# A change to a kernel

A Trainium2 kernel in raw Bass for eight cores. Each change is traced through the code before it is run; then its result is given, and at the end why.

## The inputs

From the reference program:

~~~python
D_MODEL = 1024
BATCH = 1
SEQ = 2048
DEPTH = 1
MIX_WIDTH = D_MODEL
CONV_WIDTH = MIX_WIDTH // 2
SSM_WIDTH = MIX_WIDTH - CONV_WIDTH
CONV_KERNEL = 31
SSM_GROUP = 16
SSM_GROUPS = SSM_WIDTH // SSM_GROUP
SSM_STATE = 64
IN_COLS = 2 * CONV_WIDTH + SSM_WIDTH
FFN_HIDDEN = ((8 * D_MODEL + 3 * 256 - 1) // (3 * 256)) * 256
DT_MIN = 1e-3
DT_MAX = 1e-1
NORM_EPS = 1e-6
kernel_name = "hybrid_conformer_s5_parallel_encoder"
_drawn_inputs = setup_inputs
def setup_inputs(seed: int = 0) -> dict:
    key = jax.random.key(seed)
    ks = jax.random.split(key, 24)
    f32 = jnp.float32
    L2 = (DEPTH, 2)
    def nrm(k, shape, scale):
        return jax.random.normal(k, shape, f32) * scale
    def gain(k, shape):
        return 1.0 + 0.05 * jax.random.normal(k, shape, f32)
    n_idx = jnp.arange(SSM_STATE, dtype=f32)
    a_im_base = jnp.broadcast_to(math.pi * n_idx, L2 + (SSM_GROUPS, SSM_STATE))
    return {
        "x": jax.random.normal(ks[0], (BATCH, SEQ, D_MODEL), f32),
        "mix_norm_pre": gain(ks[1], (DEPTH, D_MODEL)),
        "mix_norm_post": gain(ks[2], (DEPTH, D_MODEL)),
        "w_in": nrm(ks[3], (DEPTH, D_MODEL, IN_COLS), D_MODEL ** -0.5),
        "conv_dw_w": nrm(ks[4], (DEPTH, CONV_KERNEL, CONV_WIDTH), CONV_KERNEL ** -0.5),
        "conv_dw_b": nrm(ks[5], (DEPTH, CONV_WIDTH), 0.02),
        "conv_ln_g": gain(ks[6], (DEPTH, CONV_WIDTH)),
        "conv_ln_b": nrm(ks[7], (DEPTH, CONV_WIDTH), 0.02),
        "ssm_a_re": -0.5 + 0.01 * jax.random.normal(ks[8], L2 + (SSM_GROUPS, SSM_STATE), f32),
        "ssm_a_im": a_im_base + 0.01 * jax.random.normal(ks[9], L2 + (SSM_GROUPS, SSM_STATE), f32),
        "ssm_log_dt": jax.random.uniform(ks[10], L2 + (SSM_GROUPS,), f32, math.log(DT_MIN), math.log(DT_MAX)),
        "ssm_b_re": nrm(ks[11], L2 + (SSM_GROUPS, SSM_STATE, SSM_GROUP), (2 * SSM_GROUP) ** -0.5),
        "ssm_b_im": nrm(ks[12], L2 + (SSM_GROUPS, SSM_STATE, SSM_GROUP), (2 * SSM_GROUP) ** -0.5),
        "ssm_c_re": nrm(ks[13], L2 + (SSM_GROUPS, SSM_GROUP, SSM_STATE), (2 * SSM_STATE) ** -0.5),
        "ssm_c_im": nrm(ks[14], L2 + (SSM_GROUPS, SSM_GROUP, SSM_STATE), (2 * SSM_STATE) ** -0.5),
        "ssm_d": nrm(ks[15], (DEPTH, SSM_WIDTH), 1.0),
        "ssm_glu_w": nrm(ks[16], (DEPTH, SSM_WIDTH, SSM_WIDTH), SSM_WIDTH ** -0.5),
        "ssm_glu_b": nrm(ks[17], (DEPTH, SSM_WIDTH), 0.02),
        "w_out": nrm(ks[18], (DEPTH, MIX_WIDTH, D_MODEL), MIX_WIDTH ** -0.5),
        "ffn_norm_pre": gain(ks[19], (DEPTH, D_MODEL)),
        "ffn_norm_post": gain(ks[20], (DEPTH, D_MODEL)),
        "ffn_w_gate": nrm(ks[21], (DEPTH, D_MODEL, FFN_HIDDEN), D_MODEL ** -0.5),
        "ffn_w_up": nrm(ks[22], (DEPTH, D_MODEL, FFN_HIDDEN), D_MODEL ** -0.5),
        "ffn_w_down": nrm(ks[23], (DEPTH, FFN_HIDDEN, D_MODEL), FFN_HIDDEN ** -0.5),
    }
def setup_inputs(seed=0):
    import zlib
    import numpy as np
    out = dict(_drawn_inputs(seed))
    spreads = {}
    factors = {'conv_ln_b': 4.017,
     'ssm_a_re': 200.0,
     'ssm_glu_b': 8.0,
     'ssm_a_im': 34.608,
     'ssm_log_dt': 37.296,
     'ssm_b_re': 48.248,
     'ssm_b_im': 48.28,
     'ssm_c_re': 47.488,
     'ssm_c_im': 48.432}
    for name, (base, spread) in spreads.items():
        noise = np.random.default_rng([zlib.crc32(name.encode()), seed]).standard_normal(out[name].shape)
        drawn = base * np.exp(spread * noise) if base else spread * noise
        out[name] = __import__('jax').numpy.asarray(drawn.astype(out[name].dtype))
    for name, factor in factors.items():
        out[name] = (out[name] * factor).astype(out[name].dtype)
    return out
~~~

## The kernel

This version passes the check below. Parts that the changes do not touch are left out, as marked.

~~~python
import math
from contextlib import ExitStack
import concourse.bass as bass
from concourse import mybir
F32 = mybir.dt.float32
F32R = mybir.dt.float32r
I32 = mybir.dt.int32
ALU = mybir.AluOpType
ACT = mybir.ActivationFunctionType
P = 128
CORES = 8
EPS = 1e-6
MAGIC = 12582912.0
GROUPS, GROUP = 32, 16
CONV_TAPS = 31
CH = 8
GQ = 8
# ... lines 18 to 24 stand in the diff
SH, SPAN, SLOTS = 4, 284, 3
E_AT = (12, 15, 18, 21)
ROUND_AT = {22: 0, 23: 1, 24: 2, 25: 3, 26: 4, 28: 5, 30: 6}
ROWS_AT = (7, 8, 9, 11, 12, 13, 14, 15, 16, 18, 19, 21, 22, 23, 24, 25)
BC_AT = (9, 15, 23, 27)
WARM, WARM_X1 = 10, 9
HALF, HSIN, HABS, HCOS = 6, 7, 8, 18
SMALL = [("a_re", GROUPS), ("a_im", GROUPS), ("log_dt", GROUPS), ("mix_norm_pre", 8), ("ffn_norm_pre", 8),
         ("conv_ln_g", 4), ("conv_ln_b", 4), ("ssm_glu_b", 4), ("conv_dw_b", 4), ("carry_mask", CORES - 1),
         ("conv_dw_w", P)]
N_SMALL = sum(w for _, w in SMALL)
def hybrid_encoder(nc, t):
# ... lines 37 to 39 left out
    TOK, D = x_own.shape
    KD = D // P
# ... lines 42 to 44 left out
    G, H = GROUPS, GROUP
    NP_ = P // 2
    T = x_rows.shape[0]
    NC = T // CH
    OC = TOK // CH
    RC = NC - OC
    NSUP = RC // SUP
# ... lines 52 to 58 left out
    QUARTERS = G // GQ
    XPB = KD // 2
    STEPS = NBLK * KD
    BC = UB // CH
    PAIR = 2 * BC
    ROUNDS = NBLK // 2 * G // GR
    UNITS = ROUNDS // 2
    assert CH * H == P and 2 * NP_ == P and OC == SUP and NSUP == CORES - 1 and KD == 8 and NT == 2
    W_U, W_VG, W_GLU, W_OUT_C, W_OUT_S = 0, 4, 12, 14, 18
# ... lines 68 to 73 left out
        return nc.dram_tensor(name, shape, F32, kind="Internal").ap()
    u_d = scratch("u_scratch", [NBLK, G, H, CH, BC])
    t_d = scratch("t_scratch", [QUARTERS, H, 2 * CH, GQ * H])
    with ExitStack() as ctx:
        def sb(name, shape, dt=F32, scope=ctx):
            return scope.enter_context(nc.sbuf_tensor(name, shape, dt))
        def sem(name):
            return ctx.enter_context(nc.semaphore(name))
        def sems(name, n):
            return [sem(f"{name}{i}") for i in range(n)]
        def over(*layouts):
            made, sizes = [], []
            for layout in layouts:
                size = 0
                with ExitStack() as scope:
                    for name, shape, *dt in layout:
                        made.append(scope.enter_context(nc.sbuf_tensor(name, shape, *(dt or [F32]))))
                        size += -(-math.prod(shape[1:]) // 8) * 8
                sizes.append(size)
            sb("under_" + layouts[0][0][0], [P, max(sizes)])
            return made
# ... lines 95 to 101 left out
        at = 0
# ... lines 103 to 124 left out
        act_t = sb("act_t", [P, 2, TOK], F32, fscope)
        x1_diag = sb("x1_diag", [P, NT, P], F32, fscope)
        tmp = sb("tmp", [P, NT, D], F32, fscope)
        fscope.close()
        ef = sb("ef", [P, 2, G, P])
        f_sb, gg_odd, ccq = over([("f_sb", [P, 2, 2 * GQ, P])],
                                 [("gg_odd", [P, 2, GQ, H, CH]), ("ccq", [P, 2, G, 2, H])])
        dd, rstd_bc, rstd_diag, turned, lf, l0, taps, m_sb = over(
            [("dd", [H, G, H]), ("rstd_bc", [P, UB]), ("rstd_diag", [P, 4, P]), ("turned", [P, 2, P]),
             ("lf", [P, QUARTERS, 2, GQ, H]), ("l0", [H, QUARTERS, GQ, H])],
            [("taps", [P, CT, STRIDES * SH, LANES])],
            [("m_sb", [P, G, P])])
# ... lines 137 to 157 stand in the diff
            [("gg_even", [P, 2, GQ, H, CH]), ("bb", [P, 2, G, H]), ("pe", [P, 2, G, CH])],
            [("s_sb", [P, 2, 2, GQ, PAIR])],
            [("z_tok", [P, G // GR, P])])
        gg = lambda q: (gg_even, gg_odd)[q % 2]
        u_sb = sb("u_sb", [P, 2, GQ, PAIR])
        rows, x_cols, cin, cv, sig = over([("rows", [P, 2, D])], [("x_cols", [P, KD, CIN])],
                                          [("cin", [P, CT, CIN]), ("cv", [P, CT, TOK]), ("sig", [P, 2, CIN])])
        x_hi, x_lo, power_tmp, bi_t, _, u_st, t_hi, t_lo, cols, x_y = over(
            [("x_hi", [P, XR, UB], F32R), ("x_lo", [P, XR, UB], F32R),
             ("power_tmp", [P, 2, P]), ("bi_t", [P, 2, G, OC // RUN - 1]), ("beside_t", [P, 64]), ("u_st", [P, CT, UB])],
            [("t_hi", [P, KD, TOK], F32R), ("t_lo", [P, KD, TOK], F32R)],
            [("cols", [P, KD, CIN]), ("x_y", [P, 2, G, OC])])
# ... lines 170 to 194 left out
        def freed(n):
            kind, i = stream[n]
            step = 2 * i + 1
# ... lines 198 to 216 left out
        def weights_of_u_used(kk):
            step = STEPS - KD + 2 * kk + 1
            return x_used[step % XR], step // XR + 1
        def st_evacs(r, ri):
            early = min(r, ROUNDS // 2)
            return 8 * early + 4 * (r - early) + (ri + 1) * (4 if r < ROUNDS // 2 else 2)
        block = ctx.enter_context(nc.Block())
        @block.sync
        def _(sp):
            def store_u(b):
                for m in range(CT):
                    sp.wait_ge(s["u_evac"], CT * b + m + 1)
                    sp.dma_start(u_d[b, m * GQ:(m + 1) * GQ].rearrange("g h j c -> (g h) (j c)"), u_st[:, m, :])\
                        .then_inc(s["u_stored"], 16)
            def load_u(unit):
                pair, q = divmod(unit, QUARTERS)
                sp.wait_ge(s["u_stored"], 16 * CT * 2 * (pair + 1))
                if unit >= 2:
                    sp.wait_ge(s["st_ready"], 4 * (unit - 1))
                for half in range(2):
                    sp.dma_start(u_sb[:, unit % 2, :, half * BC:(half + 1) * BC],
# ... lines 238 to 243 stand in the diff
                sp.wait_ge(s["lf_done"], QUARTERS)
                for q in range(QUARTERS):
                    sp.dma_start(t_d[q, :, CH - 1:2 * CH - 1], lf[:, q, 1].rearrange("p g h -> p (g h)"))\
                        .then_inc(s["t_stored"], 16)
                sp.wait_ge(s["t_stored"], 16 * QUARTERS)
                for q in range(QUARTERS):
                    sp.dma_start(t_d[q, :, 0:CH], lf[:, q, 0].rearrange("p g h -> p (g h)"))\
                        .then_inc(s["t_placed"], 16)
            def store_lag0():
                sp.wait_ge(s["l_evac"], 1)
                sp.wait_ge(s["t_placed"], 16 * QUARTERS)
                for q in range(QUARTERS):
                    sp.dma_start(t_d[q, :, CH - 1], l0[:, q].rearrange("p g n -> p (g n)"))\
                        .then_inc(s["lag0_stored"], 16)
            def load_toeplitz(q):
                sp.wait_ge(s["lag0_stored"], 16 * QUARTERS)
                if q:
                    sp.wait_ge(s["m_laid"], q)
                else:
                    sp.wait_ge(s["own_normed"], KD)
# ... lines 264 to 266 left out
            def shift_columns(c):
                sp.wait_ge(s["c_done"], c + 1)
                if c >= SLOTS:
                    sp.wait_ge(s["conv_pe"], c - SLOTS + 1)
# ... lines 271 to 275 left out
            def load_residual():
                sp.wait_ge(s["scanned"], QUARTERS)
                for n in range(NT):
                    sp.dma_start(xb[:, n, :], x_own[n * P:(n + 1) * P, :]).then_inc(s["xb_landed"], 16)
                sp.wait_ge(s["xy_laid"], 2 * QUARTERS)
                for gain, n in ((gp_mix, "mix_norm_post"), (gp_ffn, "ffn_norm_post")):
                    sp.dma_start(gain[:], t[n][0].partition_broadcast(P)).then_inc(s["gp_in"], 16)
            load = lambda to, of: sp.dma_start(to, of).then_inc(s["consts_in"], 16)
            def load_w(kk):
                sp.dma_start(w_s[:, kk, :], w_units[W_U + kk]).then_inc(w_landed[kk], 16)
            def load_out_c(k):
                slot = out_slot(k)
                sp.wait_ge(*weights_of_u_used(slot))
                sp.dma_start(w_c[:, slot, :], w_units[W_OUT_C + k]).then_inc(c_landed[k], 16)
            def load_out_s(k):
                slot = out_slot(k)
                sp.wait_ge(s["conv_pe"], CT)
                sp.dma_start(w_s[:, slot, :], w_units[W_OUT_S + k]).then_inc(w_landed[slot], 16)
# ... lines 294 to 308 left out
            sp.dma_start(w_s[:, 0, 0:UB], w_units[W_U][:, 0:UB]).then_inc(s["w_first"], 16)
            sp.dma_start(raw[:, 0, 0:UB], x_units[0][:, 0:UB]).then_inc(s["x_first"], 16)
            sp.dma_start(w_s[:, 0, UB:D], w_units[W_U][:, UB:D]).then_inc(w_landed[0], 16)
            for n, (kind, i) in enumerate(stream):
                units = x_units if kind == "x" else w_units
                if n >= RAW:
                    sp.wait_ge(*freed(n - RAW))
                if n == 0:
                    sp.dma_start(raw[:, n, UB:D], units[i][:, UB:D]).then_inc(raw_landed[n], 16)
                else:
                    sp.dma_start(raw[:, n % RAW, :], units[i]).then_inc(raw_landed[n % RAW], 16)
                for piece in beside.get((kind, i), ()):
                    piece()
            for n in range(2 * NT):
                cols = slice(n % 2 * 512, (n % 2 + 1) * 512)
                sp.wait_ge(s["rows_added"], 2 * NT + n + 1)
                sp.dma_start(out[n // 2 * P:(n // 2 + 1) * P, cols], xb[:, n // 2, cols]).then_inc(s["out_stored"], 16)
            sp.wait_ge(s["out_stored"], 32 * NT)
        def gg_product(engine, q, o, n, c):
            qg = slice(GQ * q, GQ * q + GQ)
            shape = [P, GQ, H, CH]
            return engine.tensor_tensor(o, pe[:, n, qg, :].unsqueeze(2).broadcast_to(shape),
                                        bb[:, c, qg, :].unsqueeze(3).broadcast_to(shape), ALU.mult)
        whole = slice(0, P)
        def step(engine, link_, cur, prev, level, gs, o, b1, b2, shape):
            pr = qr_t[:, level:level + 1, gs]
            pi = qi_t[:, level, :, gs]
            if len(shape) == 4:
                pr, pi = pr.unsqueeze(3), pi.unsqueeze(3)
            link_(engine.tensor_tensor(b1, prev, pr.broadcast_to(shape), ALU.mult), False)
            link_(engine.tensor_tensor(b2, prev[:, ::-1], pi.broadcast_to(shape), ALU.mult))
# ... lines 340 to 375 stand in the diff
            engine.tensor_tensor(w_lo[:, i % RING, :], raw[:, n % RAW, :], w_hi[:, i % RING, :].bitcast(F32),
                                 ALU.subtract).then_inc(split_done[i % RING], 1)
        def f_part(engine, link_, q, part, scratch):
            qg = slice(GQ * q, GQ * q + GQ)
            shape = [P, GQ, H, CH]
            place_, g0 = f_at[q]
            pa = lambda n: pf[:, n, qg, :].unsqueeze(2).broadcast_to(shape)
            co = lambda n: cc[:, n, qg, :].unsqueeze(3).broadcast_to(shape)
            ri, k = divmod(part, 3)
            o = place_[:, ri, g0:g0 + GQ, :].rearrange("p g (h j) -> p g h j", j=CH)
            if k == 0:
                link_(engine.tensor_tensor(o, pa(0), co((0, 2)[ri]), ALU.mult))
            elif k == 1:
                link_(engine.tensor_tensor(scratch, pa(1), co((1, 0)[ri]), ALU.mult))
            else:
                link_(engine.tensor_tensor(o, o, scratch, ALU.subtract))
        @block.gpsimd
        def _(pool):
# ... lines 394 to 406 left out
            for half, d in ((slice(0, NP_), 0), (slice(NP_, P), 1)):
                pool.tensor_copy(ccq[half, 0, :, d], cc[half, 0]).then_inc(s["cq_ready"], 1)
                pool.tensor_copy(ccq[half, 1, :, d], cc[half, 2]).then_inc(s["cq_ready"], 1)
            pool.tensor_tensor(dd[:], dd[:], ident[0:H, 0:H].unsqueeze(1).broadcast_to([H, G, H]), ALU.mult)\
# ... lines 411 to 413 left out
                chained[0] += 1
                ins.then_inc(s["pool_chain"], 1)
                pool.wait_ge(s["pool_chain"], chained[0])
            def copy(o, a):
                chain(pool.tensor_copy(o, a))
            def negated(o, a):
# ... lines 420 to 427 stand in the diff
                chain(pool.tensor_tensor(out_re, p1, p2, ALU.subtract))
                product(p1, ar, bi)
                product(p2, ai, br)
                chain(pool.tensor_tensor(out_im, p1, p2, ALU.add))
            def powers_for_f():
# ... lines 433 to 483 stand in the diff
                    for parts, slots, at in ((fwd, slice(0, NSUP), 0), (bwd, slice(4, NSUP), 0), (bwd, slice(0, 4), 3)):
                        n = slots.stop - slots.start
                        of_sup = mask[parts, slots].unsqueeze(1).broadcast_to([NP_, G, n])
                        product(to[parts, :, at:at + n], of[parts, :, slots], of_sup)
                copy(ci_t[:, 1], ci_t[:, 0])
                negated(ci_t[:, 0], ci_t[:, 0])
# ... lines 490 to 498 stand in the diff
            pool.wait_ge(s["lane_ready"], 1)
            pool.wait_ge(s["lag0_stored"], 16 * QUARTERS)
            pool.wait_ge(s["u_evac"], CT * NBLK)
            shape = [P, STRIDES * SH, LANES]
            for c in range(CT):
                pool.tensor_tensor(taps[:, c], conv_w[:, c].unsqueeze(2).broadcast_to(shape),
                                   lane[:].unsqueeze(1).broadcast_to(shape), ALU.mult).then_inc(s["taps_laid"], 1)
            pool.wait_ge(s["mean_copied"], 1)
            for k in range(CT):
                pool.tensor_tensor(cv[:, k, :], cv[:, k, :], ln_mean, ALU.subtract).then_inc(s["dev_done"], 1)
# ... lines 509 to 518 left out
        def _(act):
            def scale_w(n):
# ... lines 521 to 525 left out
                act.activation(w_hi[:, i, cols], w_s[:, i, cols], ACT.Copy).then_inc(whi_done[i], 1)
            def split_hi(i):
# ... lines 528 to 530 left out
                act.activation(w_hi[:, i % RING, :], raw[:, n % RAW, :], ACT.Copy).then_inc(whi_done[i % RING], 1)
            def x_hi_step(n):
                at = place["x", n // 2]
                act.wait_ge(raw_landed[at % RAW], 16 * (at // RAW + 1))
# ... lines 535 to 552 left out
            def copy_bc(i):
# ... lines 554 to 556 left out
                act.activation(rstd_bc[:], ps[:, 4, :], ACT.Copy).then_inc(s["bc_copied"], 1)
            def evacuate_u(b, tiles=range(CT)):
                if b:
                    act.wait_ge(s["u_stored"], 16 * CT * b)
                for m in tiles:
                    if m < CT - 1:
                        act.wait_ge(s["u_ready"], (CT - 1) * b + m + 1)
                    else:
                        step = KD * b + KD - 1
                        act.wait_ge(x_used[step % XR], step // XR + 1)
                    act.activation(u_st[:, m, :], ps[:, m, :], ACT.Copy).then_inc(s["u_raw"], 1)
            def evacuate_e(q):
                for r in range(4):
                    act.wait_ge(s["et_ready"], 4 * q + r + 1)
                    g0 = GQ * q + 4 * (r % 2)
                    act.activation(ef[:, r // 2, g0:g0 + 4, :], ps[:, 6 + r % 2, :].rearrange("p (g n) -> p g n", g=4),
                                   ACT.Copy).then_inc(s["e_evac"], 1)
# ... lines 574 to 579 left out
            def lay_responses(q):
                act.wait_ge(s["lt_ready"], q + 1)
                act.activation(lf[:, q].rearrange("p f g h -> p g f h"),
                               ps[:, 5, 2 * P:4 * P].rearrange("p (g f h) -> p g f h", g=GQ, f=2), ACT.Copy)\
                    .then_inc(s["lf_done"], 1)
            def evacuate_states(r):
                unit = r // 2
                if r == 0:
                    act.wait_ge(s["l_ready"], QUARTERS)
                    act.wait_ge(s["et_ready"], 4 * QUARTERS)
                if unit >= 2:
                    act.wait_ge(s["folded"], unit - 1)
                gs = slice(GR * (r % 2), GR * (r % 2) + GR)
                g_own = slice(GR * r, GR * r + GR)
                first = OC if r < ROUNDS // 2 else 0
# ... lines 595 to 605 stand in the diff
                        act.activation(sw[NP_:P, ri, g_own, OC:0:-1], v[NP_:P, :, 0:OC], ACT.Copy)\
                            .then_inc(s["st_evac"], 1)
            def sines():
                act.wait_ge(s["angle_ready"], 1)
                act.activation(pv[:, HSIN], pv[:, HALF], ACT.Sin).then_inc(s["trig_ready"], 1)
                act.activation(pv[:, HABS], pv[:, HALF], ACT.Abs).then_inc(s["act_chain"], 1)
                act.wait_ge(s["act_chain"], 1)
                act.activation(pv[:, HCOS], pv[:, HABS], ACT.Sin, bias=halfpi[:, 0:1], scale=-1.0)\
# ... lines 614 to 657 left out
            def lay_m(q):
# ... lines 659 to 661 left out
                act.activation(m_sb[:, GQ * q:GQ * q + GQ, :].rearrange("p g (h j) -> p g h j", j=CH),
                               m_in[:].rearrange("p j (g h) -> p g h j", g=GQ), ACT.Copy).then_inc(s["m_laid"], 1)
# ... lines 664 to 667 left out
            def lay_xy(q):
                gs = slice(GQ * q, GQ * q + GQ)
                act.wait_ge(s["scanned"], q + 1)
                act.activation(x_y[0:NP_, :, gs, :], sw[0:NP_, :, gs, 0:OC], ACT.Copy).then_inc(s["xy_laid"], 1)
                act.activation(x_y[NP_:P, :, gs, :], sw[NP_:P, :, gs, OC - 1::-1], ACT.Copy).then_inc(s["xy_laid"], 1)
# ... lines 673 to 688 left out
            act.activation(ln_mean, ps[:, 0, 0:TOK], ACT.Copy).then_inc(s["mean_copied"], 1)
# ... lines 690 to 710 left out
            for half in range(2):
                act.wait_ge(s["y_ready"], half + 1)
# ... lines 713 to 715 left out
            act.activation(z_by_j[:, 0:CH // 2], ps[:, 6, :].rearrange("p (j k c) -> p j k c", j=CH // 2, k=CT),
                           ACT.Copy).then_inc(s["z_placed"], 1)
# ... lines 718 to 769 left out
        def _(v):
            made = [0]
            def link(ins, wait=True):
                made[0] += 1
                ins.then_inc(s["dve_chain"], 1)
                if wait:
                    v.wait_ge(s["dve_chain"], made[0])
# ... lines 777 to 785 left out
            def cmul(out_re, out_im, ar, ai, br, bi, shape):
                n = math.prod(shape[1:])
                pat = {2: "p (a) -> p a", 3: "p (a b) -> p a b"}[len(shape)]
                sizes = dict(zip("ab", shape[1:]))
                p1 = g1[:, 0:n].rearrange(pat, **sizes)
                p2 = g2[:, 0:n].rearrange(pat, **sizes)
                tt(p1, ar, br, ALU.mult)
                tt(p2, ai, bi, ALU.mult)
                tt(out_re, p1, p2, ALU.subtract)
                tt(p1, ar, bi, ALU.mult)
                tt(p2, ai, br, ALU.mult)
                tt(out_im, p1, p2, ALU.add)
            def low_x(n):
                at = place["x", n // 2] % RAW
                v.wait_ge(x_hi_done[n % XR], (n - KD) // XR + 1)
                v.tensor_tensor(x_lo[:, n % XR, :], raw[:, at, n % 2 * UB:(n % 2 + 1) * UB],
                                x_hi[:, n % XR, :].bitcast(F32), ALU.subtract).then_inc(x_lo_done[n % XR], 1)
            def low_w(n):
# ... lines 804 to 806 left out
                v.tensor_tensor(w_lo[:, i, cols], w_s[:, i, cols], w_hi[:, i, cols].bitcast(F32),
                                ALU.subtract).then_inc(split_done[i], 1)
# ... lines 809 to 823 left out
            dt_, xr, th, em, pow2, kk_, hs, c1, sn, ar1, ai, den, qr, qi, t1_, ar = (pv[:, n] for n in
                (0, 1, 2, 3, 4, 5, HSIN, 9, 10, 11, 12, 13, 14, 15, 16, 17))
            lr, li = lam_re, lam_im
            def discretise_1():
# ... lines 828 to 838 left out
                v.sem_inc(s["angle_ready"], 1)
# ... lines 840 to 867 left out
            def discretise_3():
# ... lines 869 to 878 left out
                v.sem_inc(s["step_powers"], 1)
# ... lines 880 to 885 left out
            def add_d():
                v.wait_ge(s["cq_ready"], 6)
                v.wait_ge(s["lag0_ready"], 1)
                v.tensor_tensor(l0[:].rearrange("p q g h -> p (q g h)"), ps[0:H, 5, :],
                                dd[:].rearrange("p g h -> p (g h)"), ALU.add).then_inc(s["l_evac"], 1)
            def real_products(q):
                if q >= 2:
                    v.wait_ge(s["l_ready"], q - 1)
                    v.wait_ge(s["et_ready"], 4 * (q - 1))
                p2 = g12[:].rearrange("p (g h j) -> p g h j", g=GQ, h=H)
                link(gg_product(v, q, gg(q)[:, 0], 0, 0))
                link(gg_product(v, q, p2, 1, 1))
                link(v.tensor_tensor(gg(q)[:, 0], gg(q)[:, 0], p2, ALU.subtract))
# ... lines 899 to 906 stand in the diff
                    v.wait_ge(s["l_ready"], QUARTERS)
                    v.wait_ge(s["et_ready"], 4 * QUARTERS)
# ... lines 909 to 915 stand in the diff
                v.wait_ge(s["std_ready"], i + 1)
                link(v.reciprocal(rstd_b[:, i, :], std_b[:, i, :]))
                if i:
                    v.wait_ge(s["bc_ready"], i)
                for n in range(4):
                    v.tensor_scalar(rstd_diag[:, n, :], ident[:], rstd_b[:, i, n:n + 1], float(CW), ALU.mult, ALU.mult)\
# ... lines 922 to 937 left out
            def normalise_columns():
                v.wait_ge(s["own_rstd"], 2)
                v.wait_ge(s["columns_in"], 16)
                for n in range(XR):
                    v.wait_ge(x_used[n], STEPS // XR)
                for k in range(KD):
                    v.scalar_tensor_tensor(out=cols[:, k, :], in0=x_cols[:, k, :], scalar=g_mix[:, k:k + 1],
# ... lines 945 to 954 stand in the diff
                runs = sw[:, :, :, 1:OC + 1].rearrange("p a g (i k) -> p a g i k", k=RUN)
                b1, b2 = (a.rearrange("p a g n -> p (a g n)")[:, 0:2 * G * (OC // RUN)]
                          .rearrange("p (a g i) -> p a g i", a=2, g=G) for a in (t1[:], t2[:]))
                for k in steps:
                    cur = runs[:, :, :, :, k]
                    complex_step(cur, runs[:, :, :, :, k - 1], 0, slice(0, G), [(whole, cur)], b1, b2,
                                 [P, 2, G, OC // RUN])
            def local_starts():
# ... lines 963 to 969 stand in the diff
                def scratch_of(*dims):
                    n = math.prod(dims)
                    names = "abcd"[:len(dims)]
                    pat = f"p ({' '.join(names)}) -> p {' '.join(names)}"
                    return (a.rearrange("p a g n -> p (a g n)")[:, 0:n].rearrange(pat, **dict(zip(names, dims)))
                            for a in (t1[:], t2[:]))
                b1, b2 = scratch_of(2, GQ, NSUP)
                shape = [P, 2, GQ, NSUP]
                link(v.tensor_tensor(b1, sup[:, :, gs], cr_t[:, gs].unsqueeze(1).broadcast_to(shape), ALU.mult), False)
                link(v.tensor_tensor(b2, sup[:, ::-1, gs], ci_t[:, :, gs], ALU.mult))
                link(v.tensor_tensor(b1, b1, b2, ALU.add))
                link(v.tensor_reduce(sw[:, :, gs, 0], b1, mybir.AxisListType.X, ALU.add))
                b1, b2 = scratch_of(2, GQ, OC // RUN - 1)
                shape = [P, 2, GQ, OC // RUN - 1]
                first = sw[:, :, gs, 0:1]
                to = sw[:, :, gs, RUN:OC:RUN]
                link(v.tensor_tensor(b1, first.broadcast_to(shape), br_t[:, gs].unsqueeze(1).broadcast_to(shape), ALU.mult),
                     False)
                link(v.tensor_tensor(b2, first[:, ::-1].broadcast_to(shape), bi_t[:, :, gs], ALU.mult))
                link(v.tensor_tensor(b1, b1, b2, ALU.add))
                link(v.tensor_tensor(to, to, b1, ALU.add))
                b1, b2 = scratch_of(2, GQ, OC // RUN, RUN - 1)
# ... lines 992 to 1005 stand in the diff
            def gate_conv(m):
                v.wait_ge(s["sig_done"], m + 1)
                v.tensor_tensor(cin[:, m, :], ps[:, 2 * (m % 2), 0:CIN], sig[:, m % 2, :], ALU.mult)\
                    .then_inc(s["c_done"], 1)
            v.wait_ge(s["pool_consts"], 3)
            v.wait_ge(s["ident_ready"], 1)
            v.wait_ge(s["small_in"], 16)
            v.tensor_reduce(lane[:], ident[:].rearrange("p (b n) -> p n b", b=SH), mybir.AxisListType.X, ALU.add)\
# ... lines 1014 to 1050 left out
            v.wait_ge(s["powers_made"], 1)
            output_matrices(0, 0)
            low_x(26)
            output_matrices(0, 1)
            output_matrices(1, 0)
            low_x(27)
            rstd_diagonals(3)
            scale_u(2)
            output_matrices(1, 1)
# ... lines 1060 to 1078 stand in the diff
            scan_runs(range(RUN // 2, RUN))
            gate_conv(2)
# ... lines 1081 to 1103 stand in the diff
                .then_inc(s["z_placed"], 1)
            for k in range(CT):
                v.wait_ge(s["gate_done"], k + 1)
                v.wait_ge(s["z_placed"], 2)
                v.tensor_tensor(sg[:, k, :], sg[:, k, :], z_ch[:, k, :], ALU.mult).then_inc(s["s_done"], 1)
            def residual(n, col, bank, gain, before, ready, last=False):
                halves = [slice(a * 512, (a + 1) * 512) for a in range(2)]
                def with_gain(a):
                    v.wait_ge(s["row_squares"], before + a + 1)
                    if a == 0:
                        v.tensor_scalar(part[:, col:col + 1], ssq[:, 2 * col:2 * col + 1], 1.0 / D, EPS, ALU.mult, ALU.add)\
# ... lines 1115 to 1122 left out
                for a, cols in enumerate(halves):
# ... lines 1124 to 1126 left out
                    v.scalar_tensor_tensor(out=xb[:, n, cols], in0=tmp[:, n, cols], scalar=rstd[:, col:col + 1],
                                           in1=xb[:, n, cols], op0=ALU.mult, op1=ALU.add).then_inc(s["rows_added"], 1)
# ... lines 1129 to 1154 left out
        def _(pe_):
            def split_product(o, w, a, weights_first, start, stop):
                if weights_first:
                    parts = ((w[0], a[0]), (w[0], a[1]), (w[1], a[0]))
                else:
                    parts = ((a[0], w[0]), (a[0], w[1]), (a[1], w[0]))
# ... lines 1161 to 1174 left out
            def responses(q):
# ... lines 1176 to 1179 left out
                flat = lambda a: a.rearrange("p a b -> p (a b)")
                for g in range(GQ):
                    quad, at = slice(2 * H * (g % 4), 2 * H * (g % 4 + 1)), g // 4 * P
# ... lines 1183 to 1191 left out
            def lag_zero():
                pe_.wait_ge(s["lf_done"], QUARTERS)
# ... lines 1194 to 1198 left out
            def project_first_u(n):
                at = place["x", n // 2] % RAW
                pe_.wait_ge(s["scaled_done"], n + 1)
                pe_.wait_ge(*((s["x_first"], 16) if n == 0 else (raw_landed[at], 16 * (place["x", n // 2] // RAW + 1))))
# ... lines 1203 to 1208 left out
            def project_u(n):
                b, kd = divmod(n, KD)
                unit = W_U + kd // 2
                if b == 1:
                    pe_.wait_ge(split_done[unit], kd % 2 + 1)
# ... lines 1214 to 1241 left out
            def chunk_states(r):
                unit = r // 2
                q, g0 = unit % QUARTERS, GR * (r % 2)
                pe_.wait_ge(u_landed[unit % 2], 32 * (unit // 2 + 1))
                pe_.wait_ge(s["e_evac"], 4 * QUARTERS)
                for ri in range(2):
                    if r:
                        pe_.wait_ge(s["st_evac"], st_evacs(r - 1, ri))
# ... lines 1250 to 1377 left out
            pe_.wait_ge(s["st_evac"], st_evacs(ROUNDS - 1, 1))
            pe_.wait_ge(s["u_own_in"], 16)
            def y_round(r):
                q = r // 2
                pe_.wait_ge(s["xy_laid"], 2 * (q + 1))
                pe_.wait_ge(s["f_ready"], q + 1)
# ... lines 1384 to 1420 left out
            for n in range(NT):
                pe_.wait_ge(s["x1_ready"], n + 1)
                for bank in range(4):
                    for k in (bank, bank + 4):
                        at = k // 4 * TOK + n * P
# ... lines 1426 to 1510 left out
~~~

## The check

Each version is built for the chip and then run in the instruction-level simulator with its race detector on. The run must end, and the outputs must be finite and agree with the reference within bounds. A version can fail by a data race, a semaphore race, a deadlock, NaN or inf, wrong values, a read of memory that it has not written, or a refusal by the build. The simulator fills memory that was never written with NaN and refuses most reads of bytes that still belong to an earlier tile.

## Change 1, to the kernel above

~~~diff
--- before.py
+++ after.py
@@ -18,7 +18,6 @@
 GR = 4
 SUP = 32
 RUN = 8
-LEVELS = 5
 HALO = 16
 UB = 512
 RAW, RING, XR = 4, 4, 4
@@ -137,21 +136,21 @@
         f_at = [(f_sb, 0), (f_sb, GQ), (ef, 0), (ef, GQ)]
         u_own = sb("u_own", [P, G, OC])
         pf = sb("pf", [P, 2, G, CH])
-        qr_t = sb("qr_t", [P, LEVELS + 1, G])
-        qi_t = sb("qi_t", [P, LEVELS + 1, 2, G])
-        ar_t = sb("ar_t", [P, G, RUN])
-        ai_t = sb("ai_t", [P, 2, G, RUN])
+        qr_t = sb("qr_t", [P, 2, G])
+        qi_t = sb("qi_t", [P, 2, 2, G])
+        sup_re = sb("sup_re", [P, G, SUP])
+        sup_im = sb("sup_im", [P, G, SUP])
         br_t = cst[:, 0:3 * G].rearrange("p (g n) -> p g n", n=OC // RUN - 1)
-        pt = sb("pt", [P, GQ, H, CH])
+        pt = u_own[:].rearrange("p g c -> p (g c)").rearrange("p (g h j) -> p g h j", g=GQ, h=H)
         sup = sb("sup", [P, 2, G, NSUP])
         b_in, own_rstd, m_in, sg = over(
             [("b_in", [P, 2, G, H])], [("own_rstd", [P, CIN])], [("m_in", [P, CH, P])],
             [("sg", [P, CT, TOK])])
         sw, gp_mix, gp_ffn = over([("sw", [P, 2, G, OC + 1])], [("gp_mix", [P, D]), ("gp_ffn", [P, D])])
-        pv, pvi, pw, g12, t1, t2, chunk_pw, _, ci_t, cr_t, xb, z_ch = over(
+        pv, pvi, pw, g12, t1, t2, t12, wide_tmp, _, ci_t, cr_t, xb, z_ch = over(
             [("pv", [P, 24, G]), ("pvi", [P, G], I32), ("pw", [P, 2, CH + 1, G]), ("g12", [P, 2 * G * H])],
-            [("t1", [P, 2, GQ, PAIR // 2]), ("t2", [P, 2, GQ, PAIR // 2])],
-            [("chunk_pw", [P, 2, RUN, G]), ("after_chunk_pw", [P, 2 * GQ * PAIR - 2 * RUN * G + 352]), ("ci_t", [P, 2, G, NSUP]), ("cr_t", [P, G, NSUP])],
+            [("t1", [P, 2, GQ, PAIR // 2]), ("t2", [P, 2, GQ, PAIR // 2])], [("t12", [P, 2, GQ, PAIR])],
+            [("wide_tmp", [P, 2, RUN * G]), ("after_wide_tmp", [P, 2 * GQ * PAIR - 2 * RUN * G + 352]), ("ci_t", [P, 2, G, NSUP]), ("cr_t", [P, G, NSUP])],
             [("xb", [P, NT, D]), ("z_ch", [P, CT, TOK])])
         g1, g2 = g12[:, 0:G * H], g12[:, G * H:2 * G * H]
         gg_even, bb, pe, s_sb, z_tok = over(
@@ -238,6 +237,7 @@
                                  u_d[2 * pair + half, q * GQ:(q + 1) * GQ].rearrange("g h j c -> (h j) g c"))\
                         .then_inc(u_landed[unit % 2], 16)
             def load_own_u():
+                sp.wait_ge(s["f_ready"], 2)
                 sp.dma_start(u_own[:], u_d[0, :, :, :, 0:OC].rearrange("g h j c -> (h j) g c"))\
                     .then_inc(s["u_own_in"], 16)
             def store_responses():
@@ -340,36 +340,24 @@
             link_(engine.tensor_tensor(b1, b1, b2, ALU.add))
             for parts, to in o:
                 link_(engine.tensor_tensor(to, cur[parts], b1[parts], ALU.add))
-        def fold_unit(engine, link_, unit, b1, b2, levels):
-            pair, q = divmod(unit, QUARTERS)
-            gs = slice(GQ * q, GQ * q + GQ)
-            n = (PAIR if pair else PAIR - OC) // SUP
-            runs = s_sb[:, unit % 2, :, :, 0:n * SUP]
-            if levels[0] == LEVELS - 1:
-                engine.wait_ge(s["st_evac"], st_evacs(2 * unit + 1, 1))
-            for level in levels:
-                half = n << level
-                cur, prev = runs[:, :, :, SUP * n - half:], runs[:, :, :, SUP * n - 2 * half:SUP * n - half]
-                of = lambda a: a.rearrange("p a g n -> p a (g n)")[:, :, 0:GQ * half]\
-                    .rearrange("p a (g n) -> p a g n", g=GQ)
-                step(engine, link_, cur, prev, level, gs, [(whole, cur)], of(b1), of(b2), [P, 2, GQ, half])
-        def sum_unit(engine, link_, unit, b1, b2):
+        def fold_unit(engine, link_, unit, b):
             pair, q = divmod(unit, QUARTERS)
             gs = slice(GQ * q, GQ * q + GQ)
             n = (PAIR if pair else PAIR - OC) // SUP
             at = 3 if pair else 0
-            shape = [P, GQ, n, RUN]
-            left = s_sb[:, unit % 2, :, :, (SUP - RUN) * n:SUP * n].rearrange("p a g (k m) -> p a g m k", k=RUN)
-            flat = lambda b: b.rearrange("p a g n -> p (a g n)")[:, 0:2 * GQ * n * RUN]
-            parts = lambda b: flat(b).rearrange("p (a g m k) -> p a g m k", a=2, g=GQ, m=n)
+            shape = [P, GQ, n, SUP]
+            parts = lambda a: a.rearrange("p a g (m w) -> p a g m w", w=SUP)
+            left = parts(s_sb[:, unit % 2, :, :, 0:n * SUP])
+            b = parts(b[:, :, :, 0:n * SUP])
+            over_sups = lambda power: power[:, gs].unsqueeze(2).broadcast_to(shape)
+            engine.wait_ge(s["st_evac"], st_evacs(2 * unit + 1, 1))
             for ri in range(2):
-                link_(engine.tensor_tensor(parts(b1)[:, ri], left[:, ri],
-                                           ar_t[:, gs, ::-1].unsqueeze(2).broadcast_to(shape), ALU.mult), False)
+                link_(engine.tensor_tensor(b[:, ri], left[:, 1 - ri], over_sups(sup_im), ALU.mult), ri == 1)
             for ri in range(2):
-                link_(engine.tensor_tensor(parts(b2)[:, ri], left[:, 1 - ri],
-                                           ai_t[:, ri, gs, ::-1].unsqueeze(2).broadcast_to(shape), ALU.mult), ri == 1)
-            link_(engine.tensor_tensor(flat(b1), flat(b1), flat(b2), ALU.add))
-            link_(engine.tensor_reduce(sup[:, :, gs, at:at + n], parts(b1), mybir.AxisListType.X, ALU.add))
+                link_(engine.tensor_tensor(left[:, ri], left[:, ri], over_sups(sup_re), ALU.mult), ri == 1)
+            link_(engine.tensor_tensor(left[:, 0], left[:, 0], b[:, 0], ALU.subtract), False)
+            link_(engine.tensor_tensor(left[:, 1], left[:, 1], b[:, 1], ALU.add))
+            link_(engine.tensor_reduce(sup[:, :, gs, at:at + n], left, mybir.AxisListType.X, ALU.add))
         def low_part(engine, i):
             n = place["w", i]
             engine.wait_ge(whi_done[i % RING], splits(i))
@@ -420,8 +408,8 @@
                 chain(pool.tensor_scalar(o, a, -1.0, None, ALU.mult))
             def product(o, a, b):
                 chain(pool.tensor_tensor(o, a, b, ALU.mult))
-            def cmul(out_re, out_im, ar, ai, br, bi, n):
-                p1, p2 = ((power_tmp[:, i, 0:n * G].rearrange("p (n g) -> p n g", g=G) if n > 1 else power_tmp[:, i, 0:G])
+            def cmul(out_re, out_im, ar, ai, br, bi, n, by=power_tmp):
+                p1, p2 = ((by[:, i, 0:n * G].rearrange("p (n g) -> p n g", g=G) if n > 1 else by[:, i, 0:G])
                           for i in range(2))
                 product(p1, ar, br)
                 product(p2, ai, bi)
@@ -433,51 +421,45 @@
                 for ri in range(2):
                     copy(pf[0:NP_, ri], pw[0:NP_, ri, 1:CH + 1].rearrange("p j g -> p g j"))
                     copy(pf[NP_:P, ri], pw[NP_:P, ri, CH:0:-1].rearrange("p j g -> p g j"))
-            q_re, q_im = qr_t, qi_t[:, :, 1]
-            def doubled_powers():
-                copy(q_re[:, 0], pw[:, 0, CH])
-                copy(q_im[:, 0], pw[:, 1, CH])
-                for n in range(1, LEVELS + 1):
-                    cmul(q_re[:, n], q_im[:, n], q_re[:, n - 1], q_im[:, n - 1], q_re[:, n - 1], q_im[:, n - 1], 1)
-                negated(qi_t[:, :, 0], q_im)
-            def multiples(n, m, of_re, of_im):
+            by_power = lambda a: a[:].rearrange("p g w -> p w g")[:, ::-1]
+            a_re, a_im = by_power(sup_re), by_power(sup_im)
+            def multiples(n, m, of_re, of_im, by):
                 new, low, last = slice(n + 1, n + 1 + m), slice(1, m + 1), slice(n, n + 1)
                 if m > 1:
                     wide = lambda a: a[:, last].broadcast_to([P, m, G])
-                    cmul(of_re[:, new], of_im[:, new], of_re[:, low], of_im[:, low], wide(of_re), wide(of_im), m)
+                    cmul(of_re[:, new], of_im[:, new], of_re[:, low], of_im[:, low], wide(of_re), wide(of_im), m, by)
                 else:
-                    cmul(of_re[:, n + 1], of_im[:, n + 1], of_re[:, 1], of_im[:, 1], of_re[:, n], of_im[:, n], 1)
+                    cmul(of_re[:, n + 1], of_im[:, n + 1], of_re[:, 1], of_im[:, 1], of_re[:, n], of_im[:, n], 1, by)
             def chunk_powers():
-                a_re, a_im = chunk_pw[:, 0], chunk_pw[:, 1]
                 chain(pool.memset(a_re[:, 0], 1.0))
                 chain(pool.memset(a_im[:, 0], 0.0))
-                copy(a_re[:, 1], q_re[:, 0])
-                copy(a_im[:, 1], q_im[:, 0])
+                copy(a_re[:, 1], pw[:, 0, CH])
+                copy(a_im[:, 1], pw[:, 1, CH])
                 n = 1
-                while n < RUN - 1:
-                    m = min(n, RUN - 1 - n)
-                    multiples(n, m, a_re, a_im)
+                while n < SUP - 1:
+                    m = min(n, RUN, SUP - 1 - n)
+                    multiples(n, m, a_re, a_im, wide_tmp)
                     n += m
-                copy(ar_t[:], a_re.rearrange("p k g -> p g k"))
-                copy(ai_t[:, 1], a_im.rearrange("p k g -> p g k"))
-                negated(ai_t[:, 0], ai_t[:, 1])
+            def step_and_run_powers():
+                for n, power in enumerate((1, RUN)):
+                    copy(qr_t[:, n], a_re[:, power])
+                    copy(qi_t[:, n, 1], a_im[:, power])
+                negated(qi_t[:, :, 0], qi_t[:, :, 1])
             def start_powers():
-                at = RUN.bit_length() - 1
-                for n in range(2):
-                    copy(br_t[:, :, n], q_re[:, at + n])
-                    copy(bi_t[:, 1, :, n], q_im[:, at + n])
-                cmul(br_t[:, :, 2], bi_t[:, 1, :, 2], q_re[:, at], q_im[:, at], q_re[:, at + 1], q_im[:, at + 1], 1)
+                runs = slice(SUP - 1 - RUN, None, -RUN)
+                copy(br_t, sup_re[:, :, runs])
+                copy(bi_t[:, 1], sup_im[:, :, runs])
                 negated(bi_t[:, 0], bi_t[:, 1])
             def carry_powers():
                 c_re, c_im = (ci_t[:, ri].rearrange("p g n -> p n g")[:, ::-1] for ri in range(2))
                 chain(pool.memset(c_re[:, 0], 1.0))
                 chain(pool.memset(c_im[:, 0], 0.0))
-                copy(c_re[:, 1], q_re[:, LEVELS])
-                copy(c_im[:, 1], q_im[:, LEVELS])
+                half = SUP // 2
+                cmul(c_re[:, 1], c_im[:, 1], a_re[:, half], a_im[:, half], a_re[:, half], a_im[:, half], 1)
                 n = 1
                 while n < NSUP - 1:
                     m = min(n, NSUP - 1 - n)
-                    multiples(n, m, c_re, c_im)
+                    multiples(n, m, c_re, c_im, power_tmp)
                     n += m
                 fwd, bwd = slice(0, NP_), slice(NP_, P)
                 for to, of in ((cr_t, ci_t[:, 0]), (ci_t[:, 0], ci_t[:, 1])):
@@ -490,9 +472,9 @@
             pool.wait_ge(s["small_in"], 16)
             pool.wait_ge(s["step_powers"], 1)
             powers_for_f()
-            doubled_powers()
             chunk_powers()
             pool.sem_inc(s["powers_made"], 1)
+            step_and_run_powers()
             start_powers()
             carry_powers()
             pool.sem_inc(s["powers_made"], 1)
@@ -595,11 +577,10 @@
                 for ri in range(2):
                     act.wait_ge(s["st_ready"], 2 * r + ri + 1)
                     v = ps[:, 6 + ri, :].rearrange("p (g c) -> p g c", g=GR)
-                    to = s_sb[:, unit % 2, ri, gs, 0:PAIR - first]\
-                        .rearrange("p g (w m) -> p g m w", w=SUP)
-                    far = v[:, :, first:PAIR].rearrange("p g (m w) -> p g m w", w=SUP)
+                    to = s_sb[:, unit % 2, ri, gs, 0:PAIR - first]
+                    far = v[:, :, first:PAIR]
                     act.activation(to[0:NP_], far[0:NP_], ACT.Copy).then_inc(s["st_evac"], 1)
-                    act.activation(to[NP_:P, :, ::-1, ::-1], far[NP_:P], ACT.Copy).then_inc(s["st_evac"], 1)
+                    act.activation(to[NP_:P, :, ::-1], far[NP_:P], ACT.Copy).then_inc(s["st_evac"], 1)
                     if first:
                         act.activation(sw[0:NP_, ri, g_own, 1:OC + 1], v[0:NP_, :, 0:OC], ACT.Copy)\
                             .then_inc(s["st_evac"], 1)
@@ -899,8 +880,8 @@
                 v.sem_inc(s["gg_made"], 1)
             def imaginary_products(q):
                 link(gg_product(v, q, gg(q)[:, 1], 0, 1))
-                link(gg_product(v, q, pt[:], 1, 0))
-                link(v.tensor_tensor(gg(q)[:, 1], gg(q)[:, 1], pt[:], ALU.add))
+                link(gg_product(v, q, pt, 1, 0))
+                link(v.tensor_tensor(gg(q)[:, 1], gg(q)[:, 1], pt, ALU.add))
                 v.sem_inc(s["gg_made"], 1)
             def output_matrices(q, ri):
                 if q < 2:
@@ -909,7 +890,8 @@
                 else:
                     v.wait_ge(s["st_ready"], 4 * (QUARTERS + q - 2 + 1))
                 for product in range(3 * ri, 3 * ri + 3):
-                    f_part(v, link, q, product, pt[:])
+                    f_part(v, link, q, product, pt if q < 2 else t1[:].rearrange("p a g n -> p (a g n)")
+                           .rearrange("p (g h j) -> p g h j", g=GQ, h=H))
                 if ri:
                     v.sem_inc(s["f_ready"], 1)
             def rstd_diagonals(i):
@@ -945,10 +927,8 @@
                                            in1=own_rstd[:], op0=ALU.mult, op1=ALU.mult).then_inc(s["own_normed"], 1)
             def complex_step(*args):
                 step(v, link, *args)
-            def fold(unit, levels=(LEVELS - 1, LEVELS - 2)):
-                fold_unit(v, link, unit, t1[:], t2[:], levels)
-            def fold_rest(unit):
-                sum_unit(v, link, unit, t1[:], t2[:])
+            def fold(unit):
+                fold_unit(v, link, unit, t12[:])
                 v.sem_inc(s["folded"], 1)
             def scan_runs(steps):
                 v.wait_ge(s["st_evac"], st_evacs(ROUNDS // 2 - 1, 1))
@@ -963,7 +943,7 @@
                 for i in range(2, OC // RUN):
                     b1, b2 = (a.rearrange("p a g n -> p (a g n)")[:, 0:2 * G].rearrange("p (a g) -> p a g", a=2)
                               for a in (t1[:], t2[:]))
-                    complex_step(sw[:, :, :, RUN * i], sw[:, :, :, RUN * (i - 1)], RUN.bit_length() - 1, slice(0, G),
+                    complex_step(sw[:, :, :, RUN * i], sw[:, :, :, RUN * (i - 1)], 1, slice(0, G),
                                  [(whole, sw[:, :, :, RUN * i])], b1, b2, [P, 2, G])
             def scan_quarter(q):
                 gs = slice(GQ * q, GQ * q + GQ)
@@ -992,14 +972,16 @@
                 shape = [P, GQ, OC // RUN, RUN - 1]
                 runs = sw[:, :, gs, 0:OC].rearrange("p a g (i k) -> p a g i k", k=RUN)
                 first, to = runs[:, :, :, :, 0:1], runs[:, :, :, :, 1:RUN]
+                in_run = slice(SUP - 2, SUP - 1 - RUN, -1)
                 for ri in range(2):
                     link(v.tensor_tensor(b1[:, ri], first[:, ri].broadcast_to(shape),
-                                         ar_t[:, gs, 1:RUN].unsqueeze(2).broadcast_to(shape), ALU.mult), False)
+                                         sup_re[:, gs, in_run].unsqueeze(2).broadcast_to(shape), ALU.mult), False)
                 for ri in range(2):
                     link(v.tensor_tensor(b2[:, ri], first[:, 1 - ri].broadcast_to(shape),
-                                         ai_t[:, ri, gs, 1:RUN].unsqueeze(2).broadcast_to(shape), ALU.mult), ri == 1)
-                flat = lambda b: b.rearrange("p a b c d -> p (a b c d)")
-                link(v.tensor_tensor(flat(b1), flat(b1), flat(b2), ALU.add))
+                                         sup_im[:, gs, in_run].unsqueeze(2).broadcast_to(shape), ALU.mult), ri == 1)
+                flat = lambda b: b.rearrange("p b c d -> p (b c d)")
+                for ri, op in enumerate((ALU.subtract, ALU.add)):
+                    link(v.tensor_tensor(flat(b1[:, ri]), flat(b1[:, ri]), flat(b2[:, ri]), op), ri == 1)
                 for ri in range(2):
                     link(v.tensor_tensor(to[:, ri], to[:, ri], b1[:, ri], ALU.add), ri == 1)
                 v.sem_inc(s["scanned"], 1)
@@ -1060,19 +1042,15 @@
             low_x(28)
             fold(0)
             low_x(29)
-            fold_rest(0)
             fold(1)
             low_x(30)
-            fold_rest(1)
             add_d()
             low_x(31)
             fold(2)
             left_rstd()
             normalise_columns()
             scale_u(3)
-            fold_rest(2)
             fold(3)
-            fold_rest(3)
             gate_conv(0)
             scan_runs(range(1, RUN // 2))
             gate_conv(1)
@@ -1081,23 +1059,19 @@
             local_starts()
             fold(4)
             gate_conv(3)
-            fold_rest(4)
             v.wait_ge(s["powers_made"], 2)
             scan_quarter(0)
             output_matrices(2, 0)
             fold(5)
-            fold_rest(5)
             scan_quarter(1)
             output_matrices(2, 1)
             fold(6)
-            fold_rest(6)
             v.wait_ge(s["lstd_ready"], 1)
             v.reciprocal(ln_rstd, ln_std).then_inc(s["lrstd_ready"], 1)
             output_matrices(3, 0)
             output_matrices(3, 1)
             scan_quarter(2)
             fold(7)
-            fold_rest(7)
             scan_quarter(3)
             v.wait_ge(s["zt_ready"], 2)
             v.tensor_copy(z_by_j[:, CH // 2:CH], ps[:, 7, :].rearrange("p (j k c) -> p j k c", j=CH // 2, k=CT))\
~~~

### Trace

1. The hunks in order.
- `LEVELS` goes.
- `qr_t`/`qi_t` shrink to two levels. `ar_t`/`ai_t` become `sup_re`/`sup_im` [P,32,32]. `pt` becomes a view of `u_own`. `chunk_pw` becomes `wide_tmp`, and `t12` is added to the overlay.
- `load_own_u` waits `f_ready` 2.
- `fold_unit` and `sum_unit` merge, working in place on `s_sb`.
- Pool `cmul` takes `by`.
- `doubled_powers` goes; `chunk_powers` makes 31 powers; `step_and_run_powers` is new; `start_powers` and `carry_powers` read the new table.
- Pool order: `step_and_run_powers` follows the first `powers_made`.
- `evacuate_states` writes plain order.
- `imaginary_products` and `output_matrices` change scratch.
- `fold` takes one argument, `local_starts` uses level 1, `scan_quarter` uses `in_run`.
- The DVE order loses every `fold_rest`.

2. Overlay sizes. PAIR is 2*64 = 128. `t1`+`t2` is 1024+1024 = 2048 elements, and `t12` is 2*8*128 = 2048. `wide_tmp` is 2*256 = 512, its pad 2048-512+352, so `ci_t` starts at 2400. `pv` 768, `pvi` 32, `pw` 576 and `g12` 1024 end at 2400. `ci_t` therefore misses `pw` and `g12`, as before. `wide_tmp` covers `pv` slots 0 to 15, the bytes `chunk_pw` covered, after the same `step_powers` wait. SBUF: `sup_re`+`sup_im` add 8 KiB, and the dropped tables and `pt` give back about 8 KiB, so growth is small.

3. Does `chunk_powers` index correctly? `by_power` maps power k to column 31-k. Trips: n=1, m=1; n=2, m=2; n=4, m=4; n=8, m=8; n=16, m=8; n=24, m=7, ending at 31. The widest product is 8*32 = 256 elements, exactly one half of `wide_tmp`. Each read power was written by an earlier `chain`, which waits. Closed.

4. Are the fold's values right? Column w carries A^(31-w). `far` is copied in order for the forward half and reversed over the whole 96 or 128 columns for the backward half, which reverses m and w as the old view did. `b[0]` = im*im-power and `b[1]` = re*im-power; then `left *= sup_re`, subtract, add, reduce over 32. Unit 0 gives n=3 into 0:3, unit 4 gives n=4 into 3:7. Each pair of links ends with a wait where the next instruction depends on it. For the reduce, a has step 1024 = 8*128, so a and g could merge; even unmerged there are four free dims, within the 4-D layout the Trainium skill's SBUF page names. Legal.

5. Can ACT overwrite `s_sb` under the in-place fold? For unit 2, ACT waits `folded` 1, which is incremented after the reduce's link. `fold(0)` itself waits `st_evacs(1, 1)` = 16. Units alternate slots, and the last, unit 7, needs `folded` 6. That orders them.

6. `pt` on `u_own`: the view is 8*16*8 = 1024 = 32*32 elements. The last uses as `pt` are the `imaginary_products` and `output_matrices(0..1)`; `f_ready` 2 follows `output_matrices(1, 1)`. The `l_ready` QUARTERS wait in `output_matrices` for q < 2 puts all gg products earlier. The DMA is held behind `f_ready` 2, and q >= 2 uses `t1`. Could the SP queue block while DVE still needs a later load, such as x for `low_x(26)`? The place of `load_own_u` in the stream is left out; nothing printed shows a cycle.

7. Who writes `qr_t` before its first reader? The Pool order is `chunk_powers()`, `pool.sem_inc(s["powers_made"], 1)`, `step_and_run_powers()`, `start_powers()`, `carry_powers()`, second `sem_inc`. So the writes `copy(qr_t[:, n], a_re[:, power])` and the two on `qi_t` come after value 1; only value 2 covers them. Formerly `doubled_powers()` stood before value 1.

8. The readers: `step` takes `qr_t[:, level:level + 1, gs]` and `qi_t[:, level, :, gs]`. It is called in `scan_runs` (level 0) and `local_starts` (level 1). DVE runs `v.wait_ge(s["powers_made"], 1)`, output matrices, folds 0 to 3, `gate_conv(0)`, `scan_runs(range(1, RUN // 2))`, `gate_conv(1)`, `scan_runs(range(RUN // 2, RUN))`, `gate_conv(2)`, `local_starts()`, `fold(4)`, `gate_conv(3)`, and only then `v.wait_ge(s["powers_made"], 2)`. Both readers precede the wait that covers their operand.

9. Does another wait order it? `scan_runs` waits only `st_evac`, incremented by ACT, whose printed waits are `st_ready`, `l_ready`, `et_ready` and `folded`. `gate_conv(0)` waits `sig_done`. Pool's printed increments after the second `powers_made` are `taps_laid` and `dev_done`. The taps serve the convolution, which follows `shift_columns`, which waits `c_done`, itself incremented by `gate_conv`. So a taps edge would reach DVE after `gate_conv(0)`, not ahead of the first `scan_runs`. PE's lines are left out, but the printed dependencies need no taps before the first gate. Pool's own `chain` waits hold Pool alone. The architecture page of the Trainium skill says engines run in parallel and synchronise only through semaphores, so Pool's early start is no order. The access is open.

10. Remaining places. `in_run` = slice(30, 23, -1) gives seven columns, powers 1 to 7; subtract and add signs match. `runs` = slice(23, None, -8) gives columns 23, 15, 7, powers 8, 16, 24, and `br_t` has width 3. `carry_powers` squares power 16 into 32. Those `br_t`, `ci_t`, `cr_t` and `bi_t` reads sit in `scan_quarter`, behind value 2. `fold` and `in_run` read `sup_re`/`sup_im`, complete at value 1.

11. Weighing: arithmetic, shapes and slot reuse hold. The hidden place of `load_own_u` leaves a small deadlock possibility. The unordered pair is Pool's writes of `qr_t`/`qi_t` against DVE's reads in `scan_runs`, in program text on every schedule; in time Pool likely finishes first, so values may be right, but nothing orders the accesses. The forecast is a data race on `qr_t` or `qi_t`.

Verdict before the run: it fails with a data race (chance of passing: 10 in 100).

### Result

The version failed with a data race.

~~~text
RaceCondition: Single-core race (core 0)
READ(qr_t) without proper synchronization with prior op WRITE(qr_t) which is Pool instruction #62, but this READ is only synchronized with Pool instructions through #61.
Prior Instruction I-572 :  PL TensorCopy out=[dt.float32@qr_t_set:[[64, 128], [1, 32]]] in=[dt.float32@sup_re_set+30:[[1024, 128], [32, 32]]]  update:S[pool_chain]++1
Current Instruction I-2139 : DVE TensorTensor wait:S[st_evac]>=64 out=[dt.float32@t1_set:[[1024, 128], [1, 256]]] in=[dt.float32@sw_set+1:[[2112, 128], [33, 64], [8, 4]], dt.float32@qr_t_set:[[64, 128], [0, 2], [1, 32], [0, 4]]] op=AluOpType.mult  update:S[dve_chain]++1
~~~

## Trying a fix

Steps 7 to 9 found this. Pool #62 is the first `copy(qr_t[:, n], a_re[:, power])`; I-2139 is the level 0 read in `scan_runs`, waiting `st_evac` 64. Both tables must be complete at `powers_made` 1, so moving the call covers both levels without delaying DVE for `carry_powers`.

~~~diff
--- before.py
+++ after.py
@@ -474,6 +474,6 @@
             powers_for_f()
             chunk_powers()
+            step_and_run_powers()
             pool.sem_inc(s["powers_made"], 1)
-            step_and_run_powers()
             start_powers()
             carry_powers()
~~~

Each copy and the `negated` wait on `pool_chain` before the first increment, and DVE waits for that value before both readers. The moved lines read only `sup_re`, `sup_im` and `qi_t`, so they need nothing from DVE; no buffer grows and no count changes. What remains is a fault hidden behind the first: the reuse of `u_own`, the in-place fold, or the left-out place of `load_own_u`. These traced clean, so passing is likely. Chance of passing: 86 in 100.

The patched version passed the check.

The pass confirms that value 1, once it covers both tables, orders the readers; the patched version was not run on a chip. This cures the fault. Two claims are too strong: "must be complete at `powers_made` 1", since waiting for 2 before the first `scan_runs` would also order them, and "These traced clean", since step 6 left `load_own_u` open. Given up: `output_matrices(0, 0)` now waits for five more Pool instructions that it does not need.

## Why change 1 failed

The rule comes from the message: a read must be ordered after the prior write. A semaphore value covers only what stands before its increment. In the old order `doubled_powers()` filled `qr_t` and `qi_t` before value 1, and that protected the readers.

The Trainium skill's architecture page says engines run in parallel and meet only through semaphores, so a chip has the same missing order. Pool probably finishes first, but nothing printed times it against DVE, so wrong values there are possible; no chip run is shown.

The trace in hindsight. The forecast of a data race was right, and steps 7 to 9 decided it. Step 2 is false where it says that SBUF "growth is small": `ar_t` and `ai_t` give back 3 KiB, the cut levels of `qr_t` and `qi_t` 1.5 KiB and `pt` 4 KiB, 8.5 KiB in all against 8 KiB added, so use falls by 512 bytes per partition. Its overlay numbers hold: `chunk_pw` and `wide_tmp` are both 512 elements, which is 16 `pv` slots of 32. Step 9's list of ACT waits is that of `evacuate_states` alone; ACT prints others, such as `lt_ready` and `angle_ready`, but none on a semaphore that the printed Pool code raises after `step_and_run_powers()`. Step 6 left the place of `load_own_u` open; the patched version keeps that wait and passes, which settles the doubt for the simulator. Step 9 also draws one conclusion that does not follow: the first `scan_runs` stands right after `gate_conv(0)`, so an edge that reaches DVE after that gate is not yet shown to miss it. The missing link is that `scan_runs` waits `st_evac` 64, the value that `fold(3)` has already waited for before `gate_conv(0)`, so this wait brings nothing that depends on the gate. Step 9 rested partly on PE lines left out, and the message confirms that at that read no edge from Pool beyond #61 had reached DVE.

To carry over. When a change moves the writes of a table to the other side of a semaphore increment, list every reader of that table and check which value each has waited for before its first read.
